# A change to a kernel

A Trainium2 kernel in raw Bass. Each change is traced through the code before it is run; then its result is given, and at the end why.

## The inputs

From the reference program:

~~~python
D_MODEL = 1024
BATCH = 1
SEQ = 1024
DEPTH = 2
DEC_BATCH = 8
DEC_SEQ = 1
PAST_LEN = 2048
PAGE_SIZE = 128
N_MIXERS = 2
N_MLA_LAYERS = (DEPTH + N_MIXERS - 1) // N_MIXERS
N_SWA_LAYERS = DEPTH // N_MIXERS
NORM_EPS = 1e-6
NEG_INF = -1e30
MLA_HEADS = 16
Q_LORA = 512
KV_LORA = 256
QK_NOPE = 128
QK_ROPE = 64
V_HEAD = 128
ROPE_THETA = 10000.0
MLA_QBLOCK = 128
MLA_WIDTH = MLA_HEADS * V_HEAD
MLA_IN = Q_LORA + KV_LORA + QK_ROPE + MLA_WIDTH
MLA_SCALE = 1.0 / math.sqrt(QK_NOPE + QK_ROPE)
SWA_HEADS = 16
SWA_KV_HEADS = 4
SWA_GROUP = SWA_HEADS // SWA_KV_HEADS
SWA_HEAD_DIM = 64
WINDOW = 128
SWA_Q = SWA_HEADS * SWA_HEAD_DIM
SWA_KV = SWA_KV_HEADS * SWA_HEAD_DIM
SWA_IN = 2 * SWA_Q + 2 * SWA_KV
SWA_SCALE = 1.0 / math.sqrt(SWA_HEAD_DIM)
kernel_name = 'hybrid_mla_swa_sink_decoder_step'
_drawn_inputs = setup_inputs
def setup_inputs(seed: int = 0) -> dict:
    key = jax.random.key(seed)
    ks = jax.random.split(key, 24)
    n_pages = PAST_LEN // PAGE_SIZE
    n_used = DEC_BATCH * n_pages
    n_phys = (5 * n_used + 3) // 4
    swa_buf = min(WINDOW, PAST_LEN)
    def nrm(k, shape, scale=1.0):
        return jax.random.normal(k, shape, jnp.float32) * scale
    def gain(k, shape):
        return 1.0 + 0.05 * jax.random.normal(k, shape, jnp.float32)
    perm = jax.random.permutation(ks[0], n_phys)
    page_table = perm[:n_used].reshape(DEC_BATCH, n_pages).astype(jnp.int32)
    return {
        'x_prompt': nrm(ks[1], (BATCH, SEQ, D_MODEL)),
        'x_sample': nrm(ks[2], (DEC_BATCH, DEC_SEQ, D_MODEL)),
        'cache_ckv': nrm(ks[3], (N_MLA_LAYERS, n_phys, PAGE_SIZE, KV_LORA)),
        'cache_kpe': nrm(ks[4], (N_MLA_LAYERS, n_phys, PAGE_SIZE, QK_ROPE)),
        'state_swa_k': nrm(ks[5], (N_SWA_LAYERS, DEC_BATCH, swa_buf, SWA_KV_HEADS, SWA_HEAD_DIM)),
        'state_swa_v': nrm(ks[6], (N_SWA_LAYERS, DEC_BATCH, swa_buf, SWA_KV_HEADS, SWA_HEAD_DIM)),
        'page_table': page_table,
        'pre_norm': gain(ks[7], (DEPTH, D_MODEL)),
        'post_norm': gain(ks[8], (DEPTH, D_MODEL)),
        'mla_w_in': nrm(ks[9], (N_MLA_LAYERS, D_MODEL, MLA_IN), D_MODEL ** -0.5),
        'mla_q_norm': gain(ks[10], (N_MLA_LAYERS, Q_LORA)),
        'mla_w_qb': nrm(ks[11], (N_MLA_LAYERS, Q_LORA, MLA_HEADS, QK_NOPE + QK_ROPE), Q_LORA ** -0.5),
        'mla_kv_norm': gain(ks[12], (N_MLA_LAYERS, KV_LORA)),
        'mla_w_uk': nrm(ks[13], (N_MLA_LAYERS, KV_LORA, MLA_HEADS, QK_NOPE), KV_LORA ** -0.5),
        'mla_w_uv': nrm(ks[14], (N_MLA_LAYERS, KV_LORA, MLA_HEADS, V_HEAD), KV_LORA ** -0.5),
        'mla_w_o': nrm(ks[15], (N_MLA_LAYERS, MLA_WIDTH, D_MODEL), MLA_WIDTH ** -0.5),
        'swa_w_in': nrm(ks[16], (N_SWA_LAYERS, D_MODEL, SWA_IN), D_MODEL ** -0.5),
        'swa_sinks': nrm(ks[17], (N_SWA_LAYERS, SWA_HEADS)),
        'swa_w_o': nrm(ks[18], (N_SWA_LAYERS, SWA_Q, D_MODEL), SWA_Q ** -0.5),
    }
def setup_inputs(seed=0):
    import zlib
    import numpy as np
    out = dict(_drawn_inputs(seed))
    spreads = {}
    factors = {}
    for name, (base, spread) in spreads.items():
        noise = np.random.default_rng([zlib.crc32(name.encode()), seed]).standard_normal(out[name].shape)
        drawn = base * np.exp(spread * noise) if base else spread * noise
        out[name] = __import__('jax').numpy.asarray(drawn.astype(out[name].dtype))
    for name, factor in factors.items():
        out[name] = (out[name] * factor).astype(out[name].dtype)
    return out
~~~

## The kernel

This version passes the check below. Parts that the changes do not touch are left out, as marked.

~~~python
from contextlib import ExitStack
import concourse.bass as bass
from concourse import mybir
P = 128
D = 1024
SEQ, DEC = 1024, 8
TOK = SEQ + DEC
NT = SEQ // P
KT = D // P
CH = TOK // 3
H = 16
QL, KVL, ROPE, NOPE = 512, 256, 64, 128
PAST, PAGE = 2048, 128
NPG = PAST // PAGE
EPS = 1e-6
# ... lines 16 to 39 left out
    def __init__(self, nc, st, tag, sem=None):
        self.tag = tag
        sem = sem or (lambda name: st.enter_context(nc.semaphore(name)))
        self.landed = [sem(f"w_landed{u}_{tag}") for u in range(2)]
        self.rounded, self.split, self.used = sem(f"w_rounded_{tag}"), sem(f"w_split_{tag}"), sem(f"w_used_{tag}")
# ... lines 45 to 49 left out
        self.raw, self.hi, self.lo = tile(0, "raw", F32), tile(1, "hi", R32), tile(2, "lo", R32)
# ... lines 51 to 56 left out
def load_weights(nc, sp, w, tiles, base, n, begun=False):
# ... lines 58 to 76 left out
def split_weights(nc, pool, w, n, first=0):
# ... lines 78 to 80 left out
def job_matmuls(nc, w, slot, ps, bank, xh, xl, k0, start, stop, tiles=range(KT)):
    for k in tiles:
        first, last = start and k == 0, stop and k == KT - 1
        wh, wl = w.hi[:, slot, k * P:(k + 1) * P], w.lo[:, slot, k * P:(k + 1) * P]
        for x, (wt, xt) in enumerate(((wh, xh), (wh, xl), (wl, xh))):
# ... lines 86 to 109 left out
    first = len(jobs)
# ... lines 111 to 134 left out
    before = (kind, x - (2 if kind in ("k", "qn") else 1))
    own = [JOB_NO[j] for j in JOBS if j[:2] == before]
# ... lines 137 to 147 left out
        self.rounded, self.split = st.enter_context(nc.semaphore("b_w_rounded")), st.enter_context(nc.semaphore("b_w_split"))
    def place(self, nc, offset):
        self.at = offset + 4096
        self.raw = nc.alloc_sbuf_tensor_at("b_w_raw", [P, 2, 512], F32, offset=offset)
        self.hi, self.lo = (nc.alloc_sbuf_tensor_at(f"b_w_{n}", [P, UNIT_COLS], R32, offset=offset + 4096 + i * UNIT_COLS * 4)
                            for i, n in enumerate(("hi", "lo")))
# ... lines 154 to 161 left out
    at, cols = unit_slot(unit)
# ... lines 163 to 168 left out
def mla_in(nc, a, g, memory, st):
    ps = g.ps
    def sb(name, shape, dt=F32):
        return memory.enter_context(nc.sbuf_tensor(name, shape, dt))
    def sem(name):
        return st.enter_context(nc.semaphore(name))
    z = sb("a_z", [P, N_Z, TOK])
    w = Weights(nc, st, "a").place(nc, memory)
    xh, xl = sb("a_xh", [P, KT, TOK], R32), sb("a_xl", [P, KT, TOK], R32)
# ... lines 178 to 181 left out
    root = sb("a_root", [P, 2, TOK])
    spread = sb("a_spread", [P, TOK])
    stat = sb("a_stat", [P, 2, NT + 1])
    diag = stage[:].rearrange("p v n -> p (v n)")[:, 0:(NT + 1) * P].rearrange("p (t n) -> p t n", n=P)
# ... lines 186 to 189 left out
    x_summed, rooted, inverted, spaced = sem("a_x_summed"), sem("a_rooted"), sem("a_inverted"), sem("a_spaced")
    replicated, s_made = sem("a_replicated"), sem("a_s_made")
# ... lines 192 to 210 left out
        for dst, src in ((g.ident, a["ident"]), (g.cos, a["cos"]), (g.sin, a["sin"])):
# ... lines 212 to 398 left out
        def job(n, slot):
            pe.wait_ge(w.split, n + 1)
            pe.wait_ge(job_read, n - 1)
            job_matmuls(nc, w, slot, ps, 3 * slot, xh, xl, 0, True, True).then_inc(w.used, 1)
# ... lines 403 to 433 left out
def mla_heads(nc, a, g, st, first):
    ps = g.ps
    def sb(name, shape, dt=F32):
        return st.enter_context(nc.sbuf_tensor(name, shape, dt))
    def sem(name):
        return st.enter_context(nc.semaphore(name))
# ... lines 440 to 460 left out
    scored, maxed, exped, inverted, normed = (sem("b_scored"), sem("b_maxed"), sem("b_exped"),
                                              sem("b_inverted"), sem("b_normed"))
# ... lines 463 to 484 left out
        own = mask[:, SEQ - (t + 1) * P:SEQ]
        return own.rearrange("p (b n) -> p b n", b=2) if t == 4 else own
    def prob_of(n, t):
        own = prob[:, n % 4, 0:(t + 1) * P]
# ... lines 489 to 788 left out
        def job(kind, x, c):
            if (kind, x, c) not in JOB_NO:
                return
            n = JOB_NO[(kind, x, c)]
            bank, at = job_bank(n), unit_slot((kind, x))[0]
            pe.wait_ge(w_split, UNIT_NO[(kind, x)] + 1)
            if n >= N_FIRST:
                bank_read(n - 1)
            elif n >= 4:
                bank_read(n - 4)
            if kind in ("qn", "qr"):
                for k in range(4):
                    own = slice(at + k * P, at + (k + 1) * P)
                    for i, (wt, xt) in enumerate(((w_hi, g.cqh), (w_hi, g.cql), (w_lo, g.cqh))):
                        mm = nc.tensor.matmul(ps[:, bank, 0:CH], wt[:, own], xt[:, k, c * CH:(c + 1) * CH],
                                              start=k == 0 and i == 0, stop=k == 3 and i == 2)
            elif kind == "k":
                for k in range(2):
                    own = slice(at + k * P, at + (k + 1) * P)
                    for i, (wt, xt) in enumerate(((w_hi, g.ckvh), (w_hi, g.ckvl), (w_lo, g.ckvh))):
                        mm = nc.tensor.matmul(ps[:, bank, :], wt[:, own], xt[:, k, c * 512:(c + 1) * 512],
                                              start=k == 0 and i == 0, stop=k == 1 and i == 2)
            else:
                for t in range(2):
                    for k in range(2):
                        own, cols = slice(at + k * 2 * P, at + (k + 1) * 2 * P), slice((2 * c + t) * P, (2 * c + t + 1) * P)
                        for i, (xt, wt) in enumerate(((g.ckvh, w_hi), (g.ckvh, w_lo), (g.ckvl, w_hi))):
                            mm = nc.tensor.matmul(ps[:, bank, t * 2 * P:(t + 1) * 2 * P], xt[:, k, cols], wt[:, own],
                                                  start=k == 0 and i == 0, stop=k == 1 and i == 2)
            mm.then_inc(pj_done, 1)
# ... lines 819 to 930 left out
ROUNDS, QUAD = 2, 4
QPAD = 32
N_TURN = 5
CHUNKS = NPG // 4
# ... lines 935 to 948 left out
def mla_samples(nc, a, g, st, heads, w):
    ps = g.ps
    def at(name, shape, offset, dt=F32):
        return nc.alloc_sbuf_tensor_at(name, shape, dt, offset=g.low + offset)
    def sem(name):
        return st.enter_context(nc.semaphore(name))
    page_bytes = QUAD * NPG * PGW * 4
    first = 8192
# ... lines 957 to 965 left out
    stat = at("c_stat", [P, 12], work + 36896)
# ... lines 967 to 981 left out
    maxed, exped, inverted = sem("c_maxed"), sem("c_exped"), sem("c_inverted")
# ... lines 983 to 1077 left out
        def keep(r, c, s):
            to, src = keep_turned(act, r, c, s)
            nc.scalar.activation(to, src, ACT.Copy).then_inc(act_kept, 1)
# ... lines 1081 to 1129 left out
        for own, to, slots, _, _ in PLACES:
            nc.scalar.activation((g.xo_h if to == "h" else g.xo_l)[:, slots, SEQ:TOK], o_s[:, own, :], ACT.Copy).then_inc(out_hi, 1)
    def vector(dve):
        def keep(r, c, s):
            to, src = keep_turned(dve, r, c, s)
            nc.vector.tensor_copy(to, src).then_inc(dve_kept, 1)
# ... lines 1136 to 1218 left out
        for own, hi_to, hi_slots, lo_to, lo_slots in PLACES:
# ... lines 1220 to 1236 left out
    def turn_rows(pe, r, c, s):
        n = item(r, c, s)
        by_pool = pool_share[r * CHUNKS + c]
        if s == 0:
            pe.wait_ge(page_in[0][r * CHUNKS + c], 16 * 4 * (QUAD - len(by_pool)))
        if s == 2 and by_pool:
            pe.wait_ge(page_in[1][r * CHUNKS + c], 16 * 4 * len(by_pool))
        if n >= 2:
            kept(pe, n - 2)
        for f in range(2):
            for k in range(4):
                mm = nc.tensor.transpose(ps[:, 2 * (n % 2) + f, k * P:(k + 1) * P],
                                         pages[r][:, 4 * c + k, s, f * P:(f + 1) * P], g.ident[:])
        mm.then_inc(rows_turned, 1)
# ... lines 1251 to 1285 left out
        def part(h, wt, x, first=False, last=False):
# ... lines 1287 to 1411 left out
SPLIT = 2 * CH
# ... lines 1413 to 1415 left out
    g.xh = nc.alloc_sbuf_tensor_at("xh", [P, KT, TOK], R32, offset=g.base)
    g.x_raw = nc.alloc_sbuf_tensor_at("x_raw", [P, KT, TOK], F32, offset=g.base)
    def at(name, shape, offset, dt=F32):
        return nc.alloc_sbuf_tensor_at(name, shape, dt, offset=g.base + offset)
    g.xl = at("xl", [P, KT, TOK], 33024, R32)
# ... lines 1421 to 1426 left out
def phase_mla_attention(nc, a, g):
    with ExitStack() as st, ExitStack() as early, ExitStack() as of_first:
        g.table_in, g.qs_kept, g.qs_rope_kept = (st.enter_context(nc.semaphore(n)) for n in ("table_in", "qs_kept", "qs_rope_kept"))
# ... lines 1430 to 1435 left out
        g.mt = nc.alloc_sbuf_tensor_at("mt", [P, KT, TOK], F32, offset=(nc.sbuf_usable_end - KT * TOK * 4) // 64 * 64)
# ... lines 1437 to 1446 left out
        def sem(name):
            return st.enter_context(nc.semaphore(name, num=next(reused)))
# ... lines 1449 to 1497 left out
def out_and_swa_front(nc, a, g, st, w, samples):
    ps = g.ps
# ... lines 1500 to 1502 left out
    def at(name, shape, offset, dt=F32):
        return nc.alloc_sbuf_tensor_at(name, shape, dt, offset=g.base + offset)
    def sem(name):
        num = next(reused, None)
        return st.enter_context(nc.semaphore(name) if num is None else nc.semaphore(name, num=num))
# ... lines 1508 to 1515 left out
    sq_early, sum_early = at("m_sq_early", [P, 2, SPLIT], 156672), at("m_sum_early", [P, SPLIT], 162176)
    raw_more = at("m_raw_more", [P, 2, D], 156672)
    sq_late, sum_late = at("m_sq_late", [P, 3, CH], 164928), at("m_sum_late", [P, CH], 169056)
    h_sum = at("f_sum", [P, TOK], 170432)
    spread = at("f_spread", [P, TOK], 140160)
    stat = at("f_stat", [P, 2, 2 * NT + 2], 113664)
# ... lines 1522 to 1529 left out
    squared_early, summed_early, read_early = sem("m_squared_early"), sem("m_summed_early"), sem("m_read_early")
    squared_late, summed_late, read_late = sem("m_squared_late"), sem("m_summed_late"), sem("m_read_late")
    totals, rooted, inverted, spaced, replicated = (sem("m_totals"), sem("m_rooted"), sem("m_inverted"), sem("m_spaced"),
                                                    sem("m_replicated"))
# ... lines 1534 to 1572 left out
        hi, lo = parts(t)
# ... lines 1574 to 1764 left out
    def tails_stored(eng):
        eng.wait_ge(tail_out, 48)
        eng.wait_ge(g.row_out, 16)
# ... lines 1768 to 1795 left out
    def vector(dve, swa_samples):
        def add_early(j):
            dve.wait_ge(squared_early, j + 1)
            if j >= 2:
                dve.wait_ge(summed_early, j - 1)
            nc.vector.tensor_tensor(sum_early[:], sum_early[:], sq_early[:, j % 2, :], ALU.add).then_inc(summed_early, 1)
        def add_late(j):
            dve.wait_ge(squared_late, j + 1)
            if j >= 2:
                dve.wait_ge(summed_late, j - 1)
            nc.vector.tensor_tensor(sum_late[:], sq_late[:, 0, :] if j == 1 else sum_late[:], sq_late[:, j % 3, :],
                                    ALU.add).then_inc(summed_late, 1)
        def rest(t):
            hi, lo = parts(t)
# ... lines 1810 to 1817 left out
        def to_unit(of, k):
            by = ps[:, 6:8, 0:CH] if of == 0 else ps[:, 7, 0:CH]
            nc.vector.tensor_tensor(halved(of, k), by, halved(of, k), ALU.mult).then_inc(unit, 1)
# ... lines 1821 to 1885 left out
        def scale(n):
# ... lines 1887 to 1892 left out
            own = slice(1 if n == 0 else 0, 3)
# ... lines 1894 to 1929 left out
    def tensor(pe, swa_samples):
        def half_job(t, bank, cs, ks=range(KT)):
            half = t % 2
            for k in ks:
                wh, wl = parts_of(t, k)
                xh, xl = high_of(g, half * KT + k), low_of(g, half * KT + k)
# ... lines 1936 to 1968 left out
        def part(n, k, cs):
            wh, wl = w.hi[:, n, k * P:(k + 1) * P], w.lo[:, n, k * P:(k + 1) * P]
# ... lines 1971 to 2015 left out
        nc.tensor.matmul(ps[:, 7, :], g.ones[:], diag_last[:, 0:4, :], start=True, stop=True).then_inc(f_replicated, 1)
        nc.tensor.matmul(ps[:, 6, 0:DEC], g.ones[:], diag_last[:, 4, P - DEC:P], start=True, stop=True).then_inc(f_replicated, 1)
# ... lines 2018 to 2022 left out
        mm.then_inc(w.used, 1)
        def job(n, slot):
            split_done(pe, first_f + n)
            job_matmuls(nc, w, slot, ps, 3 * slot, g.xh, g.xl, 0, True, True).then_inc(w.used, 1)
# ... lines 2027 to 2043 left out
    def value_tile(pe, i):
# ... lines 2045 to 2052 left out
        cols = slice(t * P, (t + 1) * P) if t < NT else slice(TOK - P, TOK)
        for k in range(KT):
            kc = slice(k * P, (k + 1) * P)
            for x, (xt, wt) in enumerate(((g.xh, wv_hi), (g.xh, wv_lo), (g.xl, wv_hi))):
                mm = nc.tensor.matmul(ps[:, 6 + i % 2, 0:256], xt[:, k, cols], wt[:, :, kc],
# ... lines 2058 to 2061 left out
    p = Programs(sync, gpsimd, scalar, vector, tensor)
    p.keep_v, p.value_tile, p.all_stored, p.queries_stored, p.gates_stored = keep_v, value_tile, all_stored, queries_stored, gates_stored
    p.gates_scaled, p.gates_done, p.values_done, p.values_made, p.value_made = (gates_scaled, gates_done, values_done, values_made,
# ... lines 2065 to 2070 stand in the diff
        return nc.alloc_sbuf_tensor_at(name, shape, dt, offset=g.base + offset)
    w = Weights(nc, None, "h", sem)
# ... lines 2073 to 2100 stand in the diff
    def split(pool, t):
        hi, lo = parts(t)
        pool.wait_ge(w.landed[t % 2], 16 * (t // 2 + 1))
        nc.gpsimd.tensor_copy(hi, w.raw[:, t % 2, :]).then_inc(w.rounded, 1)
        pool.wait_ge(w.rounded, t + 1)
        nc.gpsimd.tensor_tensor(lo, w.raw[:, t % 2, :], hi.bitcast(F32), ALU.subtract).then_inc(w.split, 1)
    def split_first(pool):
        for t in range(2):
# ... lines 2109 to 2157 stand in the diff
            u = j % 2
            act.wait_ge(w.used, j + 1)
# ... lines 2160 to 2254 stand in the diff
    RING = 3
    def at(name, shape, offset, dt=F32):
        return nc.alloc_sbuf_tensor_at(name, shape, dt, offset=g.base + offset)
    bias = [at(f"s_bias{gp}", [P, 2, R, 256], (191808, 200064)[gp]) for gp in range(2)]
# ... lines 2259 to 2264 left out
    bias_in = [[sem(f"s_bias_in{gp}{ab}") for ab in range(2)] for gp in range(2)]
    q_in = [sem(f"s_q_in{u}") for u in range(RING)]
    gate_in = [sem(f"s_gate_in{u}") for u in range(RING)]
    sunk, scored, biased, exped, inverted, normed = (sem("s_sunk"), sem("s_scored"), sem("s_biased"), sem("s_exped"),
# ... lines 2269 to 2276 left out
        return sum(len(blocks(t)) for gp, t, ab in GROUPS[:n]) + c - blocks(GROUPS[n][1]).start
    def old_blocks(n):
        return sum(GROUPS[k][1] > 0 for k in range(n))
    def sync(sp):
        def load_bias(gp, ab):
            nc.sync.dma_start(bias[gp][:, ab].rearrange("p r k -> p (r k)"),
                              a["swa_bias"][:, (2 * gp + ab) * R * 256:(2 * gp + ab + 1) * R * 256]).then_inc(bias_in[gp][ab], 16)
        def load_q(n):
            gp, t, ab = GROUPS[n]
# ... lines 2286 to 2290 left out
        def load_gate(p):
            gp, t, ab = GROUPS[2 * p]
# ... lines 2293 to 2300 left out
        for ab in range(2):
# ... lines 2302 to 2316 left out
    def gpsimd(pool):
        def sink(n):
            gp, t, ab = GROUPS[n]
# ... lines 2320 to 2322 left out
        def norm(n):
            gp, t, ab = GROUPS[n]
# ... lines 2325 to 2330 left out
        def cut(p):
            gp, t, ab = GROUPS[2 * p]
            rows, cols = slice(gp * R, (gp + 1) * R), slice(t * P, (t + 1) * P)
# ... lines 2334 to 2348 left out
    def scalar(act):
        def exponents(n, heads):
            gp, t, ab = GROUPS[n]
            act.wait_ge(sunk, n + 1)
            for r in heads:
                act.wait_ge(biased, R * n + r + 1)
                cols = slice(keys(t).start, 257)
                nc.scalar.activation(prob[:, n % SC, r, cols], prob[:, n % SC, r, cols], ACT.Exp,
                                     bias=least[:, n % SC, r:r + 1], scale=-1.0,
                                     accum_out=total[:, n % SC, r:r + 1]).then_inc(exped, 1)
# ... lines 2359 to 2365 left out
        def high(p):
            gp, t, ab = GROUPS[2 * p]
            act.wait_ge(gated, p + 1)
            nc.scalar.activation(g.xh[:, gp * R:(gp + 1) * R, t * P:(t + 1) * P], ov[:, p % 2], ACT.Copy).then_inc(y_hi, 1)
# ... lines 2370 to 2392 left out
    def vector(dve):
        def add_bias(n, heads):
            if n >= NG:
# ... lines 2396 to 2402 stand in the diff
                dve.wait_ge(turned, block_no(n - SC, 1) + 1)
            for r in heads:
                hp = (gp * R + r) * 2 + ab
                off = (r % 2) * 256
                nc.vector.tensor_tensor_reduce(prob[:, n % SC, r, keys(t)],
                                               ps[:, 2 * v + r // 2, off + keys(t).start:off + 256],
                                               bias[gp][:, ab, r, keys(t)], 1.0, g.nsinks[:, hp:hp + 1],
                                               ALU.add, ALU.min, least[:, n % SC, r:r + 1]).then_inc(biased, 1)
        def invert(n):
# ... lines 2412 to 2414 left out
            nc.vector.reciprocal(share[:, n % SC, :], total[:, n % SC, :]).then_inc(inverted, 1)
# ... lines 2416 to 2420 left out
        def apply_gate(p):
# ... lines 2422 to 2425 left out
            nc.vector.tensor_tensor(ov[:, p % 2], ps[:, 6 + p % 2, :].rearrange("p (r n) -> p r n", r=R),
                                    gate[:, p % RING], ALU.mult).then_inc(gated, 1)
# ... lines 2428 to 2449 left out
    def tensor(pe):
        def score(n):
            gp, t, ab = GROUPS[n]
# ... lines 2453 to 2466 left out
        def turn(n):
            gp, t, ab = GROUPS[n]
# ... lines 2469 to 2479 left out
        def mix(p):
            gp, t, _ = GROUPS[2 * p]
            if due(p - 1):
                pe.wait_ge(gated, p - 1)
            first = blocks(t).start
            for c in blocks(t):
                pe.wait_ge(pt_act, old_blocks(2 * p + 1) + 1) if c == 0 else pe.wait_ge(pt_dve, 2 * p + 2)
                for ab in range(2):
                    rows, own = slice(ab * 64, ab * 64 + 64), gp * P + ab * 64
# ... lines 2489 to 2508 left out
        for n in range(2, NG - 1):
            if n + 2 < NG:
                score(n + 2)
            if n % 2 == 0:
                mix(n // 2 - 1)
# ... lines 2514 to 2520 stand in the diff
        eng.wait_ge(turned, block_no(NG - 1, 1) + 1)
        eng.wait_ge(mixed, NG // 2)
    def outputs_made(eng, t):
        eng.wait_ge(y_lo, NG // 2 - NT + t + 1)
    def gates_applied(eng):
        eng.wait_ge(gated, NG // 2)
    last.attention_done, last.outputs_made, last.gates_applied, last.samples_made = attention_done, outputs_made, gates_applied, samples.made
    last.tails_stored = front.tails_stored
    front.samples_read = samples.read
    return Programs(sync, gpsimd, scalar, vector, tensor)
def swa_sample_attention(nc, a, g, sem):
    ps = g.ps
    def at(name, shape, offset):
        return nc.alloc_sbuf_tensor_at(name, shape, F32, offset=g.base + offset)
    kst, vs = g.kst, g.vs
    sc_t, sc, pt = at("t_sc_t", [P, P], 113824), at("t_sc", [P, P], 114336), at("t_pt", [P, P], 114848)
    bias = at("t_bias", [P, P], 146336)
    ov = at("t_ov", [P, 8, DEC], 146848)
    sink = at("t_sink", [P, 1], 147104)
    stat = at("t_stat", [P, 6], 147136)
# ... lines 2541 to 2544 left out
    def sync(sp):
        nc.sync.dma_start(bias[:], a["swa_bias_s"]).then_inc(row_in, 16)
# ... lines 2547 to 2552 left out
        for ab in range(2):
            nc.scalar.activation(sc_t[:].rearrange("p (c e) -> p c e", e=2)[:, :, ab],
                                 ps[:, 6 + ab, 0:P].rearrange("p (c e) -> p c e", e=2)[:, :, ab], ACT.Copy).then_inc(s_copied, 1)
    def exponents(act):
        act.wait_ge(chain, 2)
        nc.scalar.activation(sc[:], sc[:], ACT.Exp, bias=stat[:, 0:1], accum_out=stat[:, 1:2])
        nc.scalar.activation(stat[:, 2:3], stat[:, 0:1], ACT.Exp, bias=sink[:]).then_inc(exped, 1)
# ... lines 2560 to 2562 left out
    def high(act):
        act.wait_ge(gated, 2)
        nc.scalar.activation(g.xh[:, :, SEQ:TOK], ov[:], ACT.Copy).then_inc(y_hi, 1)
    def greatest(dve):
        dve.wait_ge(s_turned, 1)
        dve.wait_ge(row_in, 32)
        nc.vector.tensor_tensor(sc[:], ps[:, 6, P:2 * P], bias[:], ALU.add).then_inc(biased, 1)
        dve.wait_ge(biased, 1)
        nc.vector.tensor_reduce(stat[:, 5:6], sc[:], AX.X, ALU.max, negate=True).then_inc(chain, 1)
        dve.wait_ge(chain, 1)
        nc.vector.tensor_scalar(stat[:, 4:5], sink[:], -1.0, None, ALU.mult).then_inc(biased, 1)
        dve.wait_ge(biased, 2)
        nc.vector.tensor_tensor(stat[:, 0:1], stat[:, 5:6], stat[:, 4:5], ALU.min).then_inc(chain, 1)
# ... lines 2576 to 2584 left out
        for ab in range(2):
# ... lines 2586 to 2605 left out
    def read(pe):
# ... lines 2607 to 2624 left out
    p.scores, p.turn_scores, p.turn_prob, p.read, p.mix = scores, turn_scores, turn_prob, read, mix
# ... lines 2626 to 2629 left out
def program(nc, a):
    g = Globals()
    with ExitStack() as ctx:
# ... lines 2633 to 2638 left out
        def sb(st, name, shape, dt=F32):
            return st.enter_context(nc.sbuf_tensor(name, shape, dt))
        def scratch(name, shape, dt=F32):
            return nc.dram_tensor(name, shape, dt, kind="Internal").ap()
        g.ps = ctx.enter_context(nc.psum_tensor("ps", [P, 8, 512], F32))
        g.gate_dram = scratch("gate_scratch", [H, P, SEQ])
        g.o_dram = scratch("o_scratch", [H, P, SEQ])
        g.h1_dram = scratch("h1_scratch", [KT, P, TOK])
# ... lines 2647 to 2649 left out
        g.ident, g.ones = sb(ctx, "ident", [P, P]), sb(ctx, "ones", [P, P])
        g.eps = sb(ctx, "eps", [P, 1])
        g.gains = sb(ctx, "gains", [P, 38])
        with ExitStack() as layer:
# ... lines 2654 to 2658 left out
            with ExitStack() as st:
# ... lines 2660 to 2664 left out
                over = nc.sbuf_base
                g.cqh, g.cql = sb(st, "cqh", [P, 4, TOK], R32), sb(st, "cql", [P, 4, TOK], R32)
                g.cq_alias = nc.alloc_sbuf_tensor_at("cq_alias", [P, 8 * TOK], F32, offset=over)
# ... lines 2668 to 2674 stand in the diff
        rows, cols = w.shape
        return w.reshape(rows // D, KT, P, cols // P, P).transpose(3, 0, 2, 1, 4).reshape(-1, P, D)
    def rows(w, k):
        return w.reshape(k, P, -1).transpose(1, 0, 2).reshape(P, -1)
    w_in = x["mla_w_in"][0]
    key, latent = w_in[:, QL + KVL:QL + KVL + ROPE], w_in[:, :QL + KVL]
    swap = np.r_[ROPE // 2:ROPE, 0:ROPE // 2]
    w_in = np.concatenate([latent, key, key[:, swap], w_in[:, QL + KVL + ROPE:]], axis=1)
    heads = np.array([(2 * gp + ab) * 4 + r for gp in range(2) for r in range(4) for ab in range(2)])
    cols = (heads[:, None] * 64 + np.arange(64)[None, :]).reshape(-1)
# ... lines 2685 to 2689 left out
    half = ROPE // 2
# ... lines 2691 to 2699 left out
    bias = np.where((dist >= 0) & (dist < P), slope[:, None, None] * dist, np.float32(1e30)).astype(np.float32)
    bias = bias.reshape(2, 4, 2, P, 2 * P).transpose(3, 0, 2, 1, 4)
# ... lines 2702 to 2705 left out
    return {
# ... lines 2707 to 2710 left out
        "k_w": np.stack([rows(x["mla_w_uk"][0][:, h, :], 2) for h in range(H)]),
        "qn_w": np.stack([rows(w_qb[:, h, :NOPE], 4) for h in range(H)]),
        "qr_w": np.stack([rows(np.concatenate([w_qb[:, e, NOPE + at:NOPE + at + half] for at in (0, half) for e in pair], axis=1), 4) for pair in rope_pairs]),
        "v_w": np.stack([rows(x["mla_w_uv"][0][:, 2 * p:2 * p + 2, :].reshape(KVL, 2 * P), 2) for p in range(H // 2)]),
        "w_uk_turned": x["mla_w_uk"][0].transpose(1, 2, 0),
        "w_uv_heads": np.stack([rows(x["mla_w_uv"][0][:, h, :], 2) for h in range(H)]),
# ... lines 2717 to 2722 stand in the diff
        "cos": np.tile(np.cos(ang), (2, 1)).astype(np.float32), "sin": np.repeat((np.sin(ang) * sign).reshape(2, half, TOK), 2, axis=0).reshape(P, TOK).astype(np.float32),
        "swa_bias": bias.reshape(P, -1),
        "state_kT": old[0].reshape(DEC, P, 2, P).transpose(3, 0, 2, 1), "state_v": old[1].transpose(1, 0, 2),
        "swa_bias_s": np.tile(-slope[:, None] * near[None, :], (DEC, 1)).astype(np.float32),
    }
def kernel(**inputs):
    import numpy as _np
# ... lines 2730 to 2738 left out
    for name, shape in _OUTS:
        a[name] = nc.dram_tensor(f"out_{name}", shape, F32, kind="ExternalOutput").ap()
    program(nc, a)
    r = _run(nc, [arrays], core_ids=[0])
    out = {name: r.results[0][f"out_{name}"] for name, _ in _OUTS}
# ... lines 2744 to 2750 stand in the diff
        _np.concatenate([out["new_k_old"], k_rows[P:, None]], axis=1).reshape(swa),
        _np.concatenate([out["new_v_old"], out["new_v_row"][:, None]], axis=1).reshape(swa))
~~~

## The check

Each version is built for the chip and then run in the instruction-level simulator with its race detector on. The run must end, and the outputs must be finite and agree with the reference within bounds. A version can fail by a data race, a semaphore race, a deadlock, NaN or inf, wrong values, a read of memory that it has not written, or a refusal by the build. The simulator fills memory that was never written with NaN and refuses most reads of bytes that still belong to an earlier tile.

## Change 1, to the kernel above

~~~diff
--- before.py
+++ after.py
@@ -2065,6 +2065,14 @@
                                                                                 value_made)
     p.weights_split, p.keys_made, p.tails_stored = weights_split, keys_made, tails_stored
     return p
+LATE_ROWS = 2
+EARLY_AT = LATE_ROWS * P
+N_EARLY = TOK - EARLY_AT
+CE = N_EARLY // 2
+PIECES = ((2, 3, 4, 5), (0, 1), (6, 7))
+PIECE_BANKS = ((4, 5, 3), (0, 1, 5))
+TURN_BANKS = ((2, 4), (6, 7))
+FEATURES = (2, 3, 4, 5, 0, 1, 6, 7)
 def out_last(nc, a, g, sem):
     ps = g.ps
     def at(name, shape, offset, dt=F32):
@@ -2073,28 +2081,36 @@
     w.raw = at("w_raw_h", [P, 2, D], 66048)
     w.hi, w.lo = at("w_hi_h", [P, KT - 2, D], 74240, R32), at("w_lo_h", [P, KT - 2, D], 98816, R32)
     first_hi, first_lo = at("w_first_hi_h", [P, 2, D], 149952, R32), at("w_first_lo_h", [P, 2, D], 158144, R32)
-    early = g.x_raw
-    late = at("y_late", [P, KT, CH], 123392)
-    sq_early, sq_late = at("y_sq_early", [P, 2, SPLIT], 166336), at("y_sq_late", [P, KT, CH], 134400)
-    sum_early, sum_late = at("y_sum_early", [P, SPLIT], 145408), at("y_sum_late", [P, CH], 148160)
-    root = at("y_root", [P, SPLIT], 171840)
-    diag = at("y_diag", [P, 3, P], 74240)
-    stat = at("y_stat", [P, 2, 3], 174592)
-    mt = g.mt
-    read_early, read_late = sem("y_read_early"), sem("y_read_late")
-    squared_early, summed_early = sem("y_squared_early"), sem("y_summed_early")
-    squared_late, summed_late = sem("y_squared_late"), sem("y_summed_late")
-    totals_early, rooted_early, inverted_early = sem("y_totals_early"), sem("y_rooted_early"), sem("y_inverted_early")
-    totals_late, rooted_late, inverted_late = sem("y_totals_late"), sem("y_rooted_late"), sem("y_inverted_late")
-    spaced, replicated = sem("y_spaced"), sem("y_replicated")
-    early_in, late_in = sem("y_early_in"), sem("y_late_in")
-    unit_early, made_early = sem("y_unit_early"), sem("y_made_early")
-    unit_late, made_late, made_pool = sem("y_unit_late"), sem("y_made_late"), sem("y_made_pool")
+    late = at("y_late", [P, KT, EARLY_AT], 66048)
+    early = at("y_early", [P, KT, N_EARLY], 123392)
+    sq_early, sum_early = at("y_sq_early", [P, 2, N_EARLY], 166336), at("y_sum_early", [P, N_EARLY], 172544)
+    sq_rows = at("y_sq_rows", [P, D], 166336)
+    z_early = at("y_z_early", [P, KT, N_EARLY], 176928)
+    rows = at("y_rows", [P, LATE_ROWS, D], 201760)
+    stat = at("y_stat", [P, 2, KT - 1], 175680)
+    row_stat = at("y_row_stat", [P, LATE_ROWS, 8], 175744)
+    diag = g.x_raw[:, 0:KT - 1, EARLY_AT:EARLY_AT + P]
+    gain = at("y_xl_raw", [P, KT, TOK], 33024)[:, :, EARLY_AT:EARLY_AT + P]
+    early_tiles = tuple(range(0, N_EARLY - P, P)) + (N_EARLY - P,)
+    spread = ps[:, 6:8, :].rearrange("p b n -> p (b n)")[:, 0:N_EARLY]
+    read_early, squared_early, summed_early = sem("y_read_early"), sem("y_squared_early"), sem("y_summed_early")
+    totals, rooted, inverted, spaced, replicated = (sem("y_totals"), sem("y_rooted"), sem("y_inverted"), sem("y_spaced"),
+                                                    sem("y_replicated"))
+    early_in, late_in, gain_in = sem("y_early_in"), sem("y_late_in"), sem("y_gain_in")
+    unit_early, made_early, made_pool = sem("y_unit_early"), sem("y_made_early"), sem("y_made_pool")
+    rows_done, squared_rows, added_rows = sem("y_rows_done"), sem("y_squared_rows"), sem("y_added_rows")
+    rooted_rows, inverted_rows = sem("y_rooted_rows"), sem("y_inverted_rows")
+    gained, turned_rows, made_rows = sem("y_gained"), sem("y_turned_rows"), sem("y_made_rows")
     stored = sem("y_stored")
-    by_pool = 4
+    by_pool = (1, 3, 5, 7)
     p = Programs(None, None, None, None, None)
     def parts(t):
         return (first_hi[:, t, :], first_lo[:, t, :]) if t < 2 else (w.hi[:, t - 2, :], w.lo[:, t - 2, :])
+    def moving(own, k):
+        kc = slice(k * P, (k + 1) * P)
+        if own[0] < 2:
+            return first_hi[:, own[0]:own[-1] + 1, kc], first_lo[:, own[0]:own[-1] + 1, kc]
+        return w.hi[:, own[0] - 2:own[-1] - 1, kc], w.lo[:, own[0] - 2:own[-1] - 1, kc]
     def load_first(sp):
         for t in range(2):
             load_tile(nc, sp, w, a["w_tiles"], B_SO, 0, t)
@@ -2109,49 +2125,53 @@
             split(pool, t)
     def first_split(eng):
         eng.wait_ge(w.split, 2)
-    def job(j, bank, cs, ks=range(KT)):
+    def job(j, bank, ks=range(KT)):
         for k in ks:
             wh, wl = (x[:, k * P:(k + 1) * P] for x in parts(j))
             for x, (wt, xt) in enumerate(((wh, g.xh), (wh, g.xl), (wl, g.xh))):
-                for i, c in enumerate(cs):
-                    mm = nc.tensor.matmul(ps[:, bank + i, 0:CH], wt, xt[:, k, c * CH:(c + 1) * CH],
+                for c in range(2):
+                    cols = slice(EARLY_AT + c * CE, EARLY_AT + (c + 1) * CE)
+                    mm = nc.tensor.matmul(ps[:, bank + c, 0:CE], wt, xt[:, k, cols],
                                           start=k == 0 and x == 0, stop=k == KT - 1 and x == 2)
         if ks[-1] == KT - 1:
             mm.then_inc(w.used, 1)
     def first_half(pe):
         first_split(pe)
-        job(0, 0, (0, 1), range(KT // 2))
+        job(0, 0, range(KT // 2))
     def second_half(pe):
-        job(0, 0, (0, 1), range(KT // 2, KT))
+        job(0, 0, range(KT // 2, KT))
     def sync(sp):
         p.attention_done(sp)
         for t in range(2, KT):
             load_tile(nc, sp, w, a["w_tiles"], B_SO, t // 2, t % 2)
+        p.tails_stored(sp)
         for k in range(KT):
-            nc.sync.dma_start(late[:, k, :], g.h1_dram[k][:, SPLIT:TOK]).then_inc(late_in, 16)
+            nc.sync.dma_start(early[:, k, :], g.h1_dram[k][:, EARLY_AT:TOK]).then_inc(early_in, 16)
+        sp.wait_ge(w.split, KT)
+        for k in range(KT):
+            nc.sync.dma_start(late[:, k, :], g.h1_dram[k][:, 0:EARLY_AT]).then_inc(late_in, 16)
         sp.wait_ge(w.used, KT)
+        nc.sync.dma_start(gain, a["last_gain"].rearrange("p (k n) -> p k n", k=KT)).then_inc(gain_in, 16)
         for k in range(KT):
-            nc.sync.dma_start(early[:, k, 0:SPLIT], g.h1_dram[k][:, 0:SPLIT]).then_inc(early_in, 16)
-        for k in range(KT):
-            sp.wait_ge(made_early, k + 1)
-            nc.sync.dma_start(a["y_turned"][k][:, 0:SPLIT], early[:, k, 0:SPLIT]).then_inc(stored, 16)
-        for k in range(KT):
-            sp.wait_ge(made_pool, k + 1) if k < by_pool else sp.wait_ge(made_late, k - by_pool + 1)
-            nc.sync.dma_start(a["y_turned"][k][:, SPLIT:TOK], late[:, k, :]).then_inc(stored, 16)
-        sp.wait_ge(stored, 32 * KT)
+            sp.wait_ge(made_pool if k in by_pool else made_early, k // 2 + 1)
+            nc.sync.dma_start(a["y_turned"][k], early[:, k, :]).then_inc(stored, 16)
+        for i in range(LATE_ROWS):
+            for half in range(2):
+                own = slice(half * 512, (half + 1) * 512)
+                sp.wait_ge(made_rows, 2 * i + half + 1)
+                nc.sync.dma_start(a["y_rows"][i][:, own], rows[:, i, own]).then_inc(stored, 16)
+        sp.wait_ge(stored, 16 * (KT + 2 * LATE_ROWS))
     def gpsimd(pool):
         p.attention_done(pool)
         p.gates_applied(pool)
         p.outputs_made(pool, NT - 1)
         for t in range(2, KT):
             split(pool, t)
-        for k in range(by_pool):
-            pool.wait_ge(unit_late, k + 1)
-            pool.wait_ge(late_in, 16 * KT)
-            nc.gpsimd.tensor_tensor(late[:, k, :], late[:, k, :], mt[:, k, SPLIT:TOK], ALU.add).then_inc(made_pool, 1)
+        pool.wait_ge(early_in, 16 * KT)
+        for k in by_pool:
+            pool.wait_ge(unit_early, k + 1)
+            nc.gpsimd.tensor_tensor(early[:, k, :], early[:, k, :], z_early[:, k, :], ALU.add).then_inc(made_pool, 1)
     def scalar(act):
-        def keep(j, own, src, read):
-            nc.scalar.activation(own, src, ACT.Copy, scale=g.gains[:, 30 + j:31 + j]).then_inc(read, 1)
         p.attention_done(act)
         p.tails_stored(act)
         for j in range(KT):
@@ -2160,95 +2180,120 @@
             if j >= 2:
                 act.wait_ge(summed_early, j - 1)
             to = sum_early[:] if j == 0 else sq_early[:, u, :]
-            src = ps[:, 2 * u:2 * u + 2, 0:CH]
+            src = ps[:, 2 * u:2 * u + 2, 0:CE]
             nc.scalar.activation(to.rearrange("p (c n) -> p c n", c=2), src, ACT.Square).then_inc(squared_early, 1)
-            keep(j, mt[:, j, 0:SPLIT].rearrange("p (c n) -> p c n", c=2), src, read_early)
-        for j in range(KT):
-            act.wait_ge(w.used, KT + j + 1)
-            src = ps[:, 4 + j % 2, 0:CH]
-            nc.scalar.activation(sq_late[:, j, :], src, ACT.Square).then_inc(squared_late, 1)
-            keep(j, mt[:, j, SPLIT:TOK], src, read_late)
-            if j == 0:
-                act.wait_ge(totals_early, 2)
-                nc.scalar.activation(root[:].rearrange("p (c n) -> p c n", c=2), ps[:, 6:8, 0:CH], ACT.Sqrt,
-                                     scale=1.0 / D, bias=g.eps[:]).then_inc(rooted_early, 1)
-        act.wait_ge(totals_late, 1)
-        nc.scalar.activation(stat[:, 0, :], ps[:, 6, 0:3], ACT.Sqrt, scale=1.0 / D, bias=g.eps[:]).then_inc(rooted_late, 1)
+            nc.scalar.activation(z_early[:, j, :].rearrange("p (c n) -> p c n", c=2), src, ACT.Copy,
+                                 scale=g.gains[:, 30 + j:31 + j]).then_inc(read_early, 1)
+        act.wait_ge(totals, 1)
+        nc.scalar.activation(stat[:, 0, :], ps[:, 7, 0:KT - 1], ACT.Sqrt, scale=1.0 / D, bias=g.eps[:]).then_inc(rooted, 1)
+        for i in range(LATE_ROWS):
+            for n, own in enumerate(PIECES):
+                act.wait_ge(rows_done, 3 * i + n + 1)
+                first, width = FEATURES.index(own[0]) * P, len(own) * P
+                nc.scalar.activation(sq_rows[:, first:first + width], ps[:, PIECE_BANKS[i][n], 0:width], ACT.Square, scale=D ** -0.5,
+                                     accum_out=row_stat[:, i, n:n + 1]).then_inc(squared_rows, 1)
+            act.wait_ge(added_rows, i + 1)
+            act.wait_ge(squared_rows, 3 * (i + 1))
+            nc.scalar.activation(row_stat[:, i, 4:5], row_stat[:, i, 2:3], ACT.Sqrt, bias=row_stat[:, i, 3:4]).then_inc(rooted_rows, 1)
     def vector(dve):
         for j in range(1, KT):
             dve.wait_ge(squared_early, j + 1)
             if j >= 2:
                 dve.wait_ge(summed_early, j - 1)
             nc.vector.tensor_tensor(sum_early[:], sum_early[:], sq_early[:, j % 2, :], ALU.add).then_inc(summed_early, 1)
-        def add_late(j):
-            dve.wait_ge(squared_late, j + 1)
-            if j >= 2:
-                dve.wait_ge(summed_late, j - 1)
-            nc.vector.tensor_tensor(sum_late[:], sq_late[:, 0, :] if j == 1 else sum_late[:], sq_late[:, j, :],
-                                    ALU.add).then_inc(summed_late, 1)
-        dve.wait_ge(rooted_early, 1)
-        nc.vector.reciprocal(root[:], root[:]).then_inc(inverted_early, 1)
-        dve.wait_ge(inverted_early, 1)
+        dve.wait_ge(rooted, 1)
+        nc.vector.reciprocal(stat[:, 1, :], stat[:, 0, :]).then_inc(inverted, 1)
+        dve.wait_ge(inverted, 1)
+        dve.wait_ge(w.used, KT)
+        nc.vector.tensor_tensor(diag, g.ident[:].unsqueeze(1).to_broadcast([P, KT - 1, P]),
+                                stat[:, 1, :].unsqueeze(2).to_broadcast([P, KT - 1, P]), ALU.mult).then_inc(spaced, 1)
+        def gain_piece(i, n):
+            first, width = FEATURES.index(PIECES[n][0]), len(PIECES[n]) * P
+            dve.wait_ge(rows_done, 3 * i + n + 1)
+            nc.vector.tensor_tensor(rows[:, i, first * P:first * P + width].rearrange("p (k n) -> p k n", n=P),
+                                    ps[:, PIECE_BANKS[i][n], 0:width].rearrange("p (k n) -> p k n", n=P),
+                                    gain[:, first:first + len(PIECES[n]), :], ALU.mult).then_inc(gained, 1)
+        def add_squares(i):
+            dve.wait_ge(squared_rows, 3 * i + 2)
+            nc.vector.scalar_tensor_tensor(out=row_stat[:, i, 3:4], in0=row_stat[:, i, 0:1], scalar=EPS, in1=row_stat[:, i, 1:2],
+                                           op0=ALU.add, op1=ALU.add).then_inc(added_rows, 1)
+        def finish(i):
+            dve.wait_ge(rooted_rows, i + 1)
+            nc.vector.reciprocal(row_stat[:, i, 5:6], row_stat[:, i, 4:5]).then_inc(inverted_rows, 1)
+            dve.wait_ge(inverted_rows, i + 1)
+            dve.wait_ge(turned_rows, i + 1)
+            dve.wait_ge(gained, 3 * (i + 1))
+            for half in range(2):
+                own = slice(half * 512, (half + 1) * 512)
+                nc.vector.scalar_tensor_tensor(out=rows[:, i, own], in0=rows[:, i, own], scalar=row_stat[:, i, 5:6],
+                                               in1=ps[:, TURN_BANKS[i][half], :], op0=ALU.mult, op1=ALU.add).then_inc(made_rows, 1)
+        def to_unit(k):
+            nc.vector.tensor_tensor(z_early[:, k, :], spread, z_early[:, k, :], ALU.mult).then_inc(unit_early, 1)
+        def add_early(k):
+            dve.wait_ge(unit_early, k + 1)
+            nc.vector.tensor_tensor(early[:, k, :], early[:, k, :], z_early[:, k, :], ALU.add).then_inc(made_early, 1)
+        dve.wait_ge(replicated, 1)
         dve.wait_ge(read_early, KT)
         dve.wait_ge(early_in, 16 * KT)
-        for k in range(KT):
-            nc.vector.tensor_tensor(mt[:, k, 0:SPLIT], mt[:, k, 0:SPLIT], root[:], ALU.mult).then_inc(unit_early, 1)
-            if k:
-                dve.wait_ge(unit_early, k)
-                nc.vector.tensor_tensor(early[:, k - 1, 0:SPLIT], early[:, k - 1, 0:SPLIT], mt[:, k - 1, 0:SPLIT],
-                                        ALU.add).then_inc(made_early, 1)
-            if 2 <= k < KT - 1:
-                add_late(k - 1)
-        dve.wait_ge(unit_early, KT)
-        nc.vector.tensor_tensor(early[:, KT - 1, 0:SPLIT], early[:, KT - 1, 0:SPLIT], mt[:, KT - 1, 0:SPLIT],
-                                ALU.add).then_inc(made_early, 1)
-        add_late(KT - 2)
-        add_late(KT - 1)
-        dve.wait_ge(rooted_late, 1)
-        nc.vector.reciprocal(stat[:, 1, :], stat[:, 0, :]).then_inc(inverted_late, 1)
-        dve.wait_ge(inverted_late, 1)
-        dve.wait_ge(w.used, 2 * KT)
-        nc.vector.tensor_tensor(diag[:], g.ident[:].unsqueeze(1).to_broadcast([P, 3, P]),
-                                stat[:, 1, :].unsqueeze(2).to_broadcast([P, 3, P]), ALU.mult).then_inc(spaced, 1)
-        dve.wait_ge(replicated, 1)
-        dve.wait_ge(read_late, KT)
-        for k in range(KT):
-            nc.vector.tensor_tensor(mt[:, k, SPLIT:TOK], ps[:, 7, 0:CH], mt[:, k, SPLIT:TOK], ALU.mult).then_inc(unit_late, 1)
-        dve.wait_ge(late_in, 16 * KT)
-        for k in range(by_pool, KT):
-            dve.wait_ge(unit_late, k + 1)
-            nc.vector.tensor_tensor(late[:, k, :], late[:, k, :], mt[:, k, SPLIT:TOK], ALU.add).then_inc(made_late, 1)
+        to_unit(0), to_unit(1), add_early(0)
+        to_unit(2), to_unit(3), add_early(2)
+        dve.wait_ge(gain_in, 16)
+        gain_piece(0, 0), gain_piece(0, 1), add_squares(0)
+        to_unit(4), to_unit(5), add_early(4)
+        gain_piece(0, 2)
+        to_unit(6), to_unit(7), add_early(6)
+        finish(0)
+        gain_piece(1, 0), gain_piece(1, 1), add_squares(1)
+        gain_piece(1, 2)
+        finish(1)
     def tensor(pe):
+        def row_piece(i, n, ks=range(KT)):
+            own, toks = PIECES[n], slice(i * P, (i + 1) * P)
+            for k in ks:
+                wh, wl = moving(own, k)
+                for x, (xt, wt) in enumerate(((g.xh, wh), (g.xh, wl), (g.xl, wh))):
+                    mm = nc.tensor.matmul(ps[:, PIECE_BANKS[i][n], 0:len(own) * P], xt[:, k, toks], wt,
+                                          start=k == 0 and x == 0, stop=k == KT - 1 and x == 2)
+            if ks[-1] == KT - 1:
+                mm.then_inc(rows_done, 1)
+        def turn_rows(i):
+            for n, k in enumerate(FEATURES):
+                mm = nc.tensor.transpose(ps[:, TURN_BANKS[i][n // 4], n % 4 * P:(n % 4 + 1) * P], late[:, k, i * P:(i + 1) * P], g.ident[:])
+            mm.then_inc(turned_rows, 1)
         for j in range(1, KT):
             pe.wait_ge(w.split, j + 1)
             if j >= 2:
                 pe.wait_ge(read_early, j - 1)
-            job(j, 2 * (j % 2), (0, 1))
+            job(j, 2 * (j % 2))
         p.outputs_made(pe, NT - 1)
-        p.samples_made(pe)
-        for j in range(KT):
-            if j >= 2:
-                pe.wait_ge(read_late, j - 1)
-            job(j, 4 + j % 2, (2,))
-            if j == 0:
-                pe.wait_ge(summed_early, KT - 1)
-                for c in range(2):
-                    nc.tensor.matmul(ps[:, 6 + c, 0:CH], g.ones[:], sum_early[:, c * CH:(c + 1) * CH],
-                                     start=True, stop=True).then_inc(totals_early, 1)
-        pe.wait_ge(rooted_early, 1)
-        pe.wait_ge(summed_late, KT - 1)
-        for t, col in enumerate((0, P, CH - P)):
-            mm = nc.tensor.matmul(ps[:, 6, t:t + 1], sum_late[:, col:col + P], g.ones[:, 0:1], start=True, stop=True)
-        mm.then_inc(totals_late, 1)
+        row_piece(0, 0, range(4))
+        pe.wait_ge(summed_early, KT - 1)
+        for n, col in enumerate(early_tiles):
+            mm = nc.tensor.matmul(ps[:, 7, n:n + 1], sum_early[:, col:col + P], g.ones[:, 0:1], start=True, stop=True)
+        mm.then_inc(totals, 1)
+        row_piece(0, 0, range(4, KT))
         pe.wait_ge(spaced, 1)
-        nc.tensor.matmul(ps[:, 7, 0:2 * P], g.ones[:], diag[:, 0:2, :].rearrange("p t n -> p (t n)"), start=True, stop=True)
-        nc.tensor.matmul(ps[:, 7, 2 * P:CH], g.ones[:], diag[:, 2, 3 * P - CH:P], start=True, stop=True).then_inc(replicated, 1)
+        pe.wait_ge(rooted, 1)
+        nc.tensor.matmul(ps[:, 6, :], g.ones[:], diag[:, 0:4, :], start=True, stop=True)
+        nc.tensor.matmul(ps[:, 7, 0:2 * P], g.ones[:], diag[:, 4:6, :], start=True, stop=True)
+        nc.tensor.matmul(ps[:, 7, 2 * P:2 * P + DEC], g.ones[:], diag[:, 6, P - DEC:P], start=True, stop=True).then_inc(replicated, 1)
+        row_piece(0, 1), row_piece(0, 2)
+        pe.wait_ge(read_early, KT)
+        pe.wait_ge(late_in, 16 * KT)
+        pe.wait_ge(squared_rows, 2)
+        pe.wait_ge(gained, 2)
+        turn_rows(0)
+        for n in range(3):
+            row_piece(1, n)
+        pe.wait_ge(unit_early, KT)
+        turn_rows(1)
     p.sync, p.gpsimd, p.scalar, p.vector, p.tensor = sync, gpsimd, scalar, vector, tensor
     p.load_first, p.split_first, p.first_split, p.first_half, p.second_half = load_first, split_first, first_split, first_half, second_half
     return p
 def swa_attention(nc, a, g, sem, front, samples, last):
     ps = g.ps
-    GROUPS = [(gp, t, ab) for gp in range(2) for t in range(NT) for ab in range(2)]
+    T_ORDER = (tuple(range(NT)), tuple(range(LATE_ROWS, NT)) + tuple(range(LATE_ROWS)))
+    GROUPS = [(gp, t, ab) for gp in range(2) for t in T_ORDER[gp] for ab in range(2)]
     NG = len(GROUPS)
     R = 4
     SC = 4
@@ -2396,7 +2441,7 @@
                 return
             gp, t, ab = GROUPS[n]
             v = n % 2
-            if t == 0:
+            if n % (2 * NT) < 2:
                 dve.wait_ge(bias_in[gp][ab], 16)
             dve.wait_ge(scored, n + 1)
             if due(n - SC + 1):
@@ -2514,7 +2559,7 @@
             turn(n)
         last.first_half(pe)
         turn(NG - 1)
-        outputs_made(pe, SPLIT // P)
+        outputs_made(pe, NT - LATE_ROWS - 1)
         last.second_half(pe)
         mix(NG // 2 - 1)
     def attention_done(eng):
@@ -2668,7 +2713,7 @@
                 g.ckvh, g.ckvl = sb(st, "ckvh", [P, 2, SEQ], R32), sb(st, "ckvl", [P, 2, SEQ], R32)
                 g.hw.place(nc, nc.sbuf_base)
                 phase_mla_attention(nc, a, g)
-_OUTS = [("y_turned", (KT, P, TOK)), ("new_ckv", (2, P, TOK)), ("new_kpe", (ROPE, TOK)), ("new_k_tail", (2, P, P + DEC)), ("new_v_tail", (P, 256)),
+_OUTS = [("y_turned", (KT, P, N_EARLY)), ("y_rows", (LATE_ROWS, P, D)), ("new_ckv", (2, P, TOK)), ("new_kpe", (ROPE, TOK)), ("new_k_tail", (2, P, P + DEC)), ("new_v_tail", (P, 256)),
          ("new_v_row", (DEC, 256)), ("new_k_old", (DEC, P - 1, 256)), ("new_v_old", (DEC, P - 1, 256))]
 def layouts(np, x):
     def tiles(w):
@@ -2717,6 +2762,7 @@
         "gains": np.concatenate([x["pre_norm"][0].reshape(KT, P).T, x["pre_norm"][1].reshape(KT, P).T,
                                  x["mla_q_norm"][0].reshape(4, P).T, x["mla_kv_norm"][0].reshape(2, P).T,
                                  x["post_norm"][0].reshape(KT, P).T, x["post_norm"][1].reshape(KT, P).T], axis=1),
+        "last_gain": np.repeat(x["post_norm"][1].reshape(KT, P)[list(FEATURES)].reshape(1, D), P, axis=0),
         "sinks": np.repeat(sinks[None, :], P, axis=0), "sinks_s": np.tile(sinks, DEC)[:, None],
         "ident": np.eye(P, dtype=np.float32),
         "mask": np.where(q + SEQ - P >= np.arange(SEQ)[None, :], 0, 1e30).astype(np.float32),
@@ -2744,7 +2790,9 @@
     k_rows = out["new_k_tail"].transpose(2, 0, 1).reshape(P + DEC, 256)
     swa = (1, -1, P, 4, 64)
     ckv, kpe = out["new_ckv"].reshape(KVL, TOK).T, out["new_kpe"].T
-    y = out["y_turned"].reshape(D, TOK).T
+    back = [FEATURES.index(k) for k in range(KT)]
+    late = out["y_rows"].reshape(EARLY_AT, KT, P)[:, back].reshape(EARLY_AT, D)
+    y = _np.concatenate([late, out["y_turned"].reshape(D, N_EARLY).T])
     return (y[:SEQ].reshape(1, SEQ, D), y[SEQ:].reshape(DEC, 1, D), ckv[:SEQ].reshape(1, 1, SEQ, KVL), kpe[:SEQ].reshape(1, 1, SEQ, ROPE),
             ckv[SEQ:].reshape(1, DEC, 1, KVL), kpe[SEQ:].reshape(1, DEC, 1, ROPE),
         k_rows[:P].reshape(swa), out["new_v_tail"].reshape(swa),
~~~

### Trace

1. Hunks in order.
 - Constants: rows 0..255 become "late rows", `N_EARLY`=776, `CE`=388; piece banks (4,5,3)/(0,1,5), turn banks (2,4)/(6,7).
 - `out_last` buffers: `late` 66048, `early` 123392, `sq_early`, `sum_early`, `sq_rows`, `z_early`, `rows`, stats; `diag` and `gain` lie inside xh/xl; new semaphores.
 - `job`: columns 256..1031, banks 2u and 2u+1.
 - sync, gpsimd, scalar, vector, tensor of `out_last`: rewritten; `p.samples_made(pe)` goes.
 - `T_ORDER`: gp 1 takes t = 2..7,0,1; the `bias_in` condition and the `outputs_made` argument follow it.
 - Outputs, `last_gain` and host assembly.

2. Bytes relative to `g.base`. `late` is 8·256·4 = 8192, 66048..74240, exactly `w.raw`. `early` is 24832, ending 148224, below `first_hi` 149952. `sq_early` ends 172544, `sum_early` 175648, `stat` 175736, `row_stat` 175808, `z_early` 201760, `rows` 209952. No two conflict except `sq_rows` over `sq_early`, by intent. The previous top was `bias[1]` at 208256; `g.base` and the usable end are not printed, so the fit cannot be totalled.

3. Does the load of `late` hit raw weights in use? `sp.wait_ge(w.split, KT)` means 8 subtractions, the last readers of raw, are done. That ends it.

4. `diag` is `x_raw[:, 0:7, 256:384]`, over xh. Do matmuls still read it? DVE has `dve.wait_ge(w.used, KT)`; jobs 0..7 are the only readers of tokens from 256 on, and row pieces read 0..255. `gain` over xl waits `sp.wait_ge(w.used, KT)` likewise. Both are safe.

5. Sample columns 1024..1031 now enter job 0, while the `samples_made` wait is gone. Is xh/xl written there by then? The lines issuing the sample gate and cut are left out. Indirect evidence: old `sum_early` (145408..148160) covered `t_ov` (146848..147104) and ACT wrote it after `attention_done`, `tails_stored` and `w.used` of 1. So in the passing code the sample readers of `ov` finish by that point. This bounds them before job 0's end, not strictly before its first half. `swa_samples` is handed to the front's vector and tensor programs. The printed lines show no violation, but this stays the chief ordering risk.

6. First-half coverage for gp 0 now reaches pair 7. `mix(14)` precedes `first_half`; where its `due` branch applies it waits gated 13, and `ov[:, p % 2]` has two slots, so old cuts should be well past pair 7; the slot wait itself is left out. Second half: `outputs_made(pe, 5)` is y_lo ≥ 16−8+6 = 14; gp 1's first six positions are t=2..7, exactly tokens 256..1023. Row pieces follow `outputs_made(pe, 7)`, y_lo 16.

7. Reordering elsewhere: `n % (2 * NT) < 2` selects n=0,1,16,17, the first use of each bias. `old_blocks` and `block_no` count over GROUPS, so they follow the order; the last group has t=1 and block 1 exists. Other t conditions are left out.

8. Early path: j=0 writes `sum_early`, j=1 slot 1, j=2 slot 0, j=3 slot 1 after `summed_early` 2, j=7 after 6. PE job j waits `read_early` j−1 for its bank pair. The seven totals columns start 0,128,...,640,648; columns 256:264 of bank 7 take tile 6's last eight partitions, tokens 768..775. `spread` flattens banks 6 and 7 to 776 columns. PE overwrites bank 7 only after `rooted`, when ACT has read it.

9. Row banks. Piece (0,0) takes bank 4 in two halves with totals in bank 7 between; `first_mm` clears one bank only, as the Trainium skill's PSUM page says, so bank 4's partial sum stands. Piece (0,2) takes bank 3, last read by job 7's ACT. PE has `pe.wait_ge(rooted, 1)` first, and ACT is strict FIFO with that square root after its last bank read and after `totals`. `turn_rows(0)` on banks 2 and 4 waits `read_early` 8, `squared_rows` 2, `gained` 2. Piece (1,2) on bank 5 comes after the same waits, covering piece (0,1). `turn_rows(1)` on 6 and 7 waits `unit_early` 8.

10. ACT squares a piece while DVE's `gain_piece` reads the same bank, both gated only by `rows_done`. Is that a conflict? The skill's PSUM page counts two engines reading one bank and quadrant as a collision on silicon. For row 0 DVE first runs four `to_unit`s and two adds after `replicated`, so overlap is unlikely; for row 1 both may start on `rows_done` 4 together. As memory accesses, two reads commute and cannot change each other's values in a race model. Whether the simulator treats them as a bank conflict is not shown; this is a live risk.

11. Waiting cycle? PE needs `spaced` ← DVE `rooted` ← ACT `totals` ← PE earlier. `turn_rows(0)` needs `gained` 2 ← `rows_done` 2 and `gain_in`, both earlier. `finish(0)` needs `rooted_rows` 1 ← `added_rows` 1 and `squared_rows` 3, then `turned_rows` 1. `unit_early` 8 comes before `finish(0)` on DVE, so `turn_rows(1)` proceeds. No cycle; the final count is 16·12 = 192 with 8+4 stores.

12. Operands and values: `gain_piece` and `finish` each have one PSUM tensor and one SBUF tensor, legal for VectorE. Moving `w.hi[:, 0:4, kc]` is 4×128 = 512 columns, one bank. Square with scale D^-0.5 sums to a mean; s0+EPS+s1 enters as bias and s2 as input, giving the right root. PIECES concatenate to FEATURES, gain is permuted alike, transposes use the same order and the host's `back` undoes it.

13. Early loads follow `attention_done(sp)` and `tails_stored(sp)`. Bytes 134400..145408 are written sooner than before; whether attention's `ov` or `gate` lies there is left out. `z_early` is written by ACT after its own `high(15)`, as old `mt` was.

14. Weighing: no certain fault emerged. The riskiest new accesses are job 0's sample columns, bounded only indirectly, and the ACT/DVE reads of one bank; the new bank reuse is closed by `pe.wait_ge(gained, 2)` with `squared_rows`. The forecast is a pass, with a race as the likeliest failure.

Verdict before the run: it passes the check (chance of passing: 66 in 100).

### Result

The version failed with a data race.

~~~text
PsumBankConflict: PSUM bank conflict (core 0): DVE READ(ps) and the earlier Activation READ(ps) both use PSUM bank 4, partitions 0-31, and nothing orders them: the earlier instruction is Activation instruction #1018 and engine DVE is only synchronized with Activation instructions through #1017.
Prior Instruction I-6186 : ACT Activation wait:S[y_rows_done]>=1 out=[dt.float32@y_sq_rows_126_set:[[1024, 128], [1, 512]], dt.float32@y_row_stat_130_set:[[16, 128], [1, 1]]] in=[dt.float32@ps_set+2048:[[4096, 128], [1, 512]], 0, 0.03125, 0] func=ActivationFunctionType.Square  update:S[y_squared_rows]++1
Current Instruction I-9158 : DVE TensorTensor wait:S[y_rows_done]>=1 out=[dt.float32@y_rows_128_set:[[2048, 128], [1, 512]]] in=[dt.float32@ps_set+2048:[[4096, 128], [1, 512]], dt.float32@y_xl_raw_131_set+256:[[8256, 128], [1032, 4], [1, 128]]] op=AluOpType.mult  update:S[y_gained]++1
~~~

## Trying a fix

Step 10 found this: on bank 4, piece (0, 0), the Square is Activation #1018, while `gain_piece(0, 0)` knows Activation only through #1017. Both wait for `y_rows_done` alone. All six `gain_piece` calls share the slip and need `squared_rows` at `3 * i + n + 1`.

~~~diff
--- before.py
+++ after.py
@@ -2210,5 +2210,5 @@
         def gain_piece(i, n):
             first, width = FEATURES.index(PIECES[n][0]), len(PIECES[n]) * P
-            dve.wait_ge(rows_done, 3 * i + n + 1)
+            dve.wait_ge(squared_rows, 3 * i + n + 1)
             nc.vector.tensor_tensor(rows[:, i, first * P:first * P + width].rearrange("p (k n) -> p k n", n=P),
                                     ps[:, PIECE_BANKS[i][n], 0:width].rearrange("p (k n) -> p k n", n=P),
~~~

Each Square follows its `rows_done` wait, so `squared_rows` carries both the tensor engine's writes and Activation's read to DVE. No cycle appears: `gain_piece(0, 2)` needs count 3, raised before Activation waits for `added_rows` 1, and row 1 needs only `add_squares(0)`. Banks 5 and 3 and row 1 are covered too. What remains is a later fault that the stop hid, in the row 1 reuse or the final values; the printed waits there look complete. Chance of passing: 88 in 100.

The patched version passed the check.

The pass confirms that all six `gain_piece` calls are ordered after their squares and that no later fault stops this check; the patched version was not run on a chip. It cures the fault and gives up the overlap of the two readers on one piece. `pe.wait_ge(squared_rows, 2)` is now redundant, since `gained` 2 implies it. "row 1 needs only `add_squares(0)`" is false: its pieces also come after `pe.wait_ge(gained, 2)`.

## Why change 1 failed

The rule stands in the message and in the Trainium skill's PSUM page: two engines on one bank and 32-partition quadrant collide, reads against reads included. Before the change ACT alone read the banks of the jobs in `out_last`: its square and its scaled copy followed each other on one engine, and DVE worked on the copy in `mt`.

On a chip, overlapping reads raise `PSUM_COLLISION` and mostly return wrong data, by that page. Whether this pair overlaps is a matter of timing (not run); row 1's first piece, released to both by `rows_done` 4, likely does.

The trace in hindsight. Step 10 named the pair and cited the rule, then set it aside: "As memory accesses, two reads commute and cannot change each other's values in a race model." The rule covers reads against reads. "For row 0 DVE first runs four `to_unit`s" argued from time where a wait was needed; the conflict was reported on row 0. What step 14 says of the bank reuse holds, but `pe.wait_ge(gained, 2)` with `squared_rows` orders TensorE after both readers, not the readers against each other, so its forecast of a pass does not follow.

Step 2's byte count holds: `sq_rows` ends at 170432, inside `sq_early`, and the top, 209952, is right. Its "The previous top was `bias[1]` at 208256" overlooks `g.mt`, which is placed against `nc.sbuf_usable_end`. The worry in step 5 about sample columns was no fault in this check: the patched version has the same lines and passed.

To carry over. When a change lets ScalarE and VectorE both consume one PSUM bank in the same 32-partition quadrant, look for a wait, direct or through another engine, that orders one reader after the other's completion; a shared wait on the matmul leaves a read-read bank conflict.
